# A change to a kernel

A Trainium2 kernel in raw Bass. Each change is traced through the code before it is run; then its result is given, and at the end why.

## The inputs

From the reference program:

~~~python
D_MODEL = 1024
BATCH = 1
SEQ = 256
DEPTH = 2
DEC_BATCH = 1
DEC_SEQ = 64
PAST_LEN = 256
CHUNK = 64
MLA_HEADS = 8
Q_RANK = 256
KV_RANK = 256
NOPE_DIM = 64
ROPE_DIM = 32
V_DIM = 64
ROPE_THETA = 10000.0
Q_BLOCK = 128
ATTN_SCALE = (NOPE_DIM + ROPE_DIM) ** -0.5
MLSTM_HEADS = 4
MLSTM_DH = 128
MLSTM_WIDTH = MLSTM_HEADS * MLSTM_DH
GMLP_GROUPS = 4
GMLP_DG = 128
GMLP_WIDTH = GMLP_GROUPS * GMLP_DG
GMLP_CHUNK = 128
BRANCH_WIDTH = 512
N_BRANCH = 3
N_EXPERTS = 16
N_GROUPS = 4
EXPERTS_PER_GROUP = N_EXPERTS // N_GROUPS
TOP_K = 2
D_EXPERT = 256
D_SHARED = 256
DN_ALPHA = (2 * DEPTH) ** 0.25
DN_BETA = (8 * DEPTH) ** -0.25
EPS = 1e-5
IN_SIZES = (Q_RANK, KV_RANK, ROPE_DIM, MLSTM_WIDTH, MLSTM_WIDTH, MLSTM_WIDTH,
            MLSTM_HEADS, MLSTM_HEADS, MLSTM_WIDTH, GMLP_WIDTH, GMLP_WIDTH, N_BRANCH * D_MODEL)
D_IN = sum(IN_SIZES)
FGATE_OFF = sum(IN_SIZES[:7])
kernel_name = 'streaming_hybrid_mla_mlstm_gmlp_moe'
~~~

The reference program's inputs, by name, type and shape:

~~~text
x_prompt: float32 [1, 256, 1024]
x_sample: float32 [1, 64, 1024]
cache_mla_ckv: float32 [2, 1, 256, 256]
cache_mla_krope: float32 [2, 1, 256, 32]
state_mlstm_c: float32 [2, 1, 4, 128, 128]
state_mlstm_n: float32 [2, 1, 4, 128]
state_mlstm_m: float32 [2, 1, 4]
w_in: float32 [2, 1024, 6696]
b_in: float32 [2, 6696]
q_norm_g: float32 [2, 256]
kv_norm_g: float32 [2, 256]
w_uq: float32 [2, 256, 768]
w_ukv: float32 [2, 256, 1024]
gmlp_ln_g: float32 [2, 512]
gmlp_ln_b: float32 [2, 512]
gmlp_ws: float32 [2, 4, 128, 128]
gmlp_bs: float32 [2, 4, 128]
w_branch: float32 [2, 3, 512, 1024]
w_out: float32 [2, 1024, 1024]
ln1_g: float32 [2, 1024]
ln1_b: float32 [2, 1024]
router_w: float32 [1024, 16]
router_b: float32 [16]
moe_w_gate: float32 [2, 16, 1024, 256]
moe_w_up: float32 [2, 16, 1024, 256]
moe_w_down: float32 [2, 16, 256, 1024]
shared_w_gate: float32 [2, 1024, 256]
shared_w_up: float32 [2, 1024, 256]
shared_w_down: float32 [2, 256, 1024]
ln2_g: float32 [2, 1024]
ln2_b: float32 [2, 1024]
~~~

## The kernel

This version passes the check below. Parts that the changes do not touch are left out, as marked.

~~~python
from contextlib import ExitStack
import concourse.bass as bass
import numpy as np
from concourse import mybir
F32, F16 = mybir.dt.float32, mybir.dt.float16
ALU = mybir.AluOpType
ACT = mybir.ActivationFunctionType
AXX = mybir.AxisListType.X
P = 128
DM, L = 1024, 2
TP, TS, PAST = 256, 64, 256
T = TP + TS
KD = DM // P
# ... lines 14 to 38 left out
LEAD = 3
# ... lines 40 to 45 left out
O0 = B0 + 12
U0 = O0 + KD
D0 = U0 + 4 * (EXPERTS + 1)
D1 = D0 + EXPERTS + 1
NB = D1 + EXPERTS + 1
assert D1 + EXPERTS + 1 == NB
def slot(l, n):
    return (l * NB + n) % SLOTS
C_FRONT, C_MLSTM, C_GATE = 0, 6, 22
C_QG, C_KVG, C_L1G, C_L1B, C_L2G, C_L2B, NPAR = 46, 48, 50, 58, 66, 74, 82
TILES = [(0, P), (P, P), (2 * P, TS)]
LN_EXP, EXP_TANH = "natural_log_exp_and_others", "exp_and_others"
class Signal:
    def __init__(self, ctx, nc, name, per, before=0):
        self.sem, self.per, self.before = ctx.enter_context(nc.semaphore(name)), per, before
    def value(self, layer, n):
        return layer * self.per + (n + self.before)
def build_trunk(nc, d):
    with ExitStack() as ctx:
        def sb(name, shape, dt=F32):
            return ctx.enter_context(nc.sbuf_tensor(name, shape, dt))
        def sig(name, per, before=0):
            return Signal(ctx, nc, name, per, before)
# ... lines 69 to 74 left out
        acc = sb("acc", [P, KD * T])
        ysq = sb("ysq", [P, 4, T])
# ... lines 77 to 118 left out
        ones_dm = sb("ones_dm", [P, P])
# ... lines 120 to 128 left out
        acc3 = acc[:, :].rearrange("p (n t) -> p n t", t=T)
# ... lines 130 to 166 left out
        k_att = [a[:, 0:4 * KEYS].rearrange("p (n t) -> p n t", t=KEYS) for a in (acc, arena_c)]
# ... lines 168 to 171 left out
        prob_t = ysq[:, :, :].rearrange("p a t -> p (a t)")[:, 0:6 * P].rearrange(
            "p (b i n) -> p b i n", b=2, i=3)
        mtmp = (gu, mo)
        mu = mu_var[:, 0:2 * T].rearrange("p (n t) -> p n t", t=T)
        var = mu_var[:, 2 * T:4 * T].rearrange("p (n t) -> p n t", t=T)
# ... lines 177 to 189 left out
        bank = [ctx.enter_context(nc.psum_tensor(f"bank{i}", [P, 512], F32)) for i in range(8)]
# ... lines 191 to 199 left out
        hi_done = sig("hi_done", NB)
        lo_done = sig("lo_done", NB)
        blk_done = sig("blk_done", NB)
# ... lines 203 to 257 left out
        o_lo = sig("o_lo", 4, 1)
        m_used = sig("m_used", 24, 4)
        m_hi = sig("m_hi", KD)
        m_lo = sig("m_lo", KD)
        acc_pre = sig("acc_pre", 2)
# ... lines 263 to 269 stand in the diff
        ln_var = sig("ln_var", 2)
        ln_std = sig("ln_std", 2)
        ln_t = sig("ln_t", 2 * KD)
        rw_h = sig("rw_h", 1)
        rw_l = sig("rw_l", 1)
# ... lines 275 to 300 left out
        gb_ps = sig("gb_ps", EXPERTS)
        u_tanh = sig("u_tanh", 2 * (EXPERTS + 1))
        u_free = sig("u_free", 2 * (EXPERTS + 1))
        u_prod = sig("u_prod", 2 * (EXPERTS + 1))
# ... lines 305 to 310 stand in the diff
            return a - 2 if a < 4 else a - 4
        def item_bank(i):
            return bank[(A0 + i) % 4]
        def item_done(l, hf, n):
# ... lines 315 to 334 left out
        def _(sp):
# ... lines 336 to 401 left out
            for n in range(SLOTS, L * NB):
# ... lines 403 to 405 left out
                if n % NB == U0 and n < NB * (L - 1):
                    layer_load(n // NB + 1)
                if n % NB == M0 + RAW + 2:
                    front_out(n // NB)
                if n % NB == M0 + RAW + 6:
                    key_rows(n // NB)
                if n % NB == A0 + RAW + 1:
                    query_rows(n // NB)
                if n % NB == A0 + RAW + 2:
                    key_rows_1(n // NB)
# ... lines 416 to 421 left out
        def _(pool):
            nc.gpsimd.memset(ones[:, :], 1.0).then_inc(consts_set.sem, 1)
            nc.gpsimd.memset(ones_dm[:, :], 1.0 / DM).then_inc(consts_set.sem, 1)
# ... lines 425 to 433 left out
        def _(act):
            A = nc.scalar.activation
            def hi_at(l, n):
                n += l * NB
                if n < L * NB:
                    act.wait_ge(loaded[n % RAW].sem, 16 * (n // RAW + 1))
                    if n >= SLOTS:
# ... lines 441 to 450 stand in the diff
                A(ln_r[:, :], var[:, 1, :], ACT.Exp, scale=-0.5).then_inc(ln_std.sem, 1)
                for c in range(KD):
                    act.wait_ge(ln_t.sem, ln_t.value(l, KD * k + c + 1))
                    if l == L - 1 and k == 1:
                        A(xT[:, c * T:(c + 1) * T], xT[:, c * T:(c + 1) * T], ACT.Identity,
                          bias=par_c[:, bias + c:bias + c + 1]).then_inc(x_hi.sem, 1)
                    else:
                        A(xhi[:, c, :], xT[:, c * T:(c + 1) * T], ACT.Identity,
                          bias=par_x[:, bias + c:bias + c + 1]).then_inc(x_hi.sem, 1)
            def square(l, k, c):
                act.wait_ge(y_done.sem, y_done.value(l, KD * k + c + 1))
                if c >= 4:
                    act.wait_ge(sq_sum.sem, sq_sum.value(l, (KD - 1) * k + max(1, c - 4)))
                A(ysq[:, c % 4, :], acc[:, c * T:(c + 1) * T], ACT.Square).then_inc(y_sq.sem, 1)
# ... lines 465 to 469 left out
            for n in range(LEAD + 1):
                hi_at(0, n)
            act.wait_ge(consts_set.sem, N_SET)
            act.wait_ge(par_in.sem, 16)
            for l in range(0, L):
                def hi_lead(g):
                    hi_at(l, g + LEAD)
                act.preload_act_table_set(LN_EXP)
# ... lines 478 to 491 left out
                for g in range(5):
                    hi_lead(g + 1)
                    act.wait_ge(blk_done.sem, blk_done.value(l, g + 1))
                    A(zf[:, g, :], bank[g % 4][:, 0:T], ACT.Identity, scale=UN,
                      bias=par_c[:, C_FRONT + g:C_FRONT + g + 1]).then_inc(z_ev.sem, 1)
                    if g == 1:
# ... lines 498 to 500 left out
                        A(r_f[:, 3, :], r_f[:, 2, :], ACT.Ln, bias=1.0).then_inc(f_ln.sem, 1)
# ... lines 502 to 505 left out
                    if g == 3:
                        act.wait_ge(z_ev.sem, z_ev.value(l, 3))
                        A(ysq[:, 0:2, :], zf[:, 1:3, :], ACT.Square).then_inc(sq_c.sem, 1)
                    if g == 4:
                        act.wait_ge(z_ev.sem, z_ev.value(l, 5))
                        A(ysq[:, 2:4, :], zf[:, 3:5, :], ACT.Square).then_inc(sq_c.sem, 1)
                for i in range(4):
                    if i < 3:
                        hi_lead(6 + i)
                    if l:
                        for c in range(2 * i, 2 * i + 2):
                            a = A(xT[:, c * T:(c + 1) * T], xT[:, c * T:(c + 1) * T], ACT.Identity,
                                  scale=1 / XS, bias=par[:, (l - 1) * NPAR + C_L2B + c:][:, 0:1])
                        if i == 3:
                            a.then_inc(x_res.sem, 1)
                    if i == 1:
                        for k in range(2):
                            act.wait_ge(rms_ps.sem, rms_ps.value(l, k + 1))
                            A(rstd[:, k, :], bank[4 + k][:, 0:T], ACT.Ln, scale=DM / RANK,
                              bias=eps_col[:, 0:1])
# ... lines 526 to 559 left out
                A(stat[:, :, 2:3], stat[:, :, 1:2], ACT.Sqrt, bias=eps_col[:, 0:1]).then_inc(gv_std.sem, 1)
                for h in range(0, MH):
                    g0 = h * MPER + M0
                    def evac(step, dst, func, par_t, col, scale=UN):
                        act.wait_ge(blk_done.sem, blk_done.value(l, g0 + (step + 1)))
                        A(dst, bank[(M0 + step) % 4][:, 0:T], func, scale=scale,
                          bias=par_t[:, bass.ds(col, 1)]).then_inc(z_ev.sem, 1)
                    def hi_m(step):
                        hi_at(l, g0 + (step + LEAD))
# ... lines 569 to 577 left out
                    for i, (t0, n) in enumerate(TILES):
                        a = A(dec_w[0:n, i, 0:n], mrow_m[0:n, bass.ds(h * T + t0, n)], ACT.Exp,
                              bias=cols[0:n, bass.ds(h + i * MH, 1)])
# ... lines 581 to 608 left out
                def hi_a(a):
                    hi_at(l, A0 + a + LEAD)
# ... lines 611 to 626 left out
                def gate_tanh(a):
                    j = gate_index(a)
                    act.wait_ge(blk_done.sem, blk_done.value(l, A0 + a + 1))
                    A(gates[:, (12 + j) * T:(13 + j) * T],
                      item_bank(11 + j if j < 2 else 22 + j)[:, 0:T], ACT.Tanh, scale=UN / 2,
                      bias=par_h[:, C_GATE + 12 + j:C_GATE + 13 + j]).then_inc(z_ev.sem, 1)
                def exps(u):
# ... lines 634 to 637 left out
                    if u % 3 < 2:
                        A(prob[:, u % 2, 0:P], b[:, 0:P], ACT.Exp, scale=ATT_SCALE,
                          bias=sm[:, 2:3], accum_out=sm[:, 4:5])
                        A(prob[:, u % 2, P:3 * P], b[:, P:3 * P], ACT.Exp, scale=ATT_SCALE,
                          bias=sm[:, 3:4], accum_out=sm[:, 5:6]).then_inc(p_exp.sem, 1)
                    else:
                        A(prob[:, u % 2, 0:T], b[:, 0:T], ACT.Exp, scale=ATT_SCALE,
                          bias=sm[:, 2:3], accum_out=sm[:, 4:5]).then_inc(p_exp.sem, 1)
# ... lines 646 to 686 left out
                out_hi(3)
                for k in range(0, 3):
                    for j in range(4):
                        hi_at(l, k * 4 + (B0 + j + LEAD))
                for c in range(KD):
# ... lines 692 to 708 stand in the diff
                def x_tokens(j):
                    for n in range(3 * j, 3 * j + 3):
                        act.wait_ge(xt_ps.sem, xt_ps.value(l, n + 1))
                        A(x_tok[:, n * 512:(n + 1) * 512], bank[4 + n % 3][:, :], ACT.Copy
                          ).then_inc(xt_ev.sem, 1)
# ... lines 714 to 717 left out
                hi_lead(U0 + 1)
                x_tokens(0)
                def shared_tanh(f):
                    act.wait_ge(blk_done.sem, blk_done.value(l, U0 + 2 * f + 1))
# ... lines 722 to 727 left out
                for j in range(1, 4):
                    x_tokens(j)
                    if j < 3:
                        hi_lead(U0 + 1 + j)
                for c in range(KD):
                    a = A(acc[:, c * T:(c + 1) * T], xT[:, c * T:(c + 1) * T], ACT.Identity,
                          scale=ALPHA / XS, bias=par_a[:, C_L1B + c:C_L1B + c + 1])
                a.then_inc(acc_pre.sem, 1)
# ... lines 736 to 739 left out
                def expert_hi(e, W, h0):
                    g0 = e * 4 + (U0 + 4)
                    for f in range(2):
                        hi_at(l, g0 + (2 * f + LEAD))
                        hi_at(l, g0 + (2 * f + 1 + LEAD))
# ... lines 745 to 753 left out
                with act.If(fits):
# ... lines 755 to 766 left out
                    hi_lead(U0 + 4)
                    for gg in range(0, GROUPS // 2):
                        for g2 in range(2):
# ... lines 770 to 772 left out
                            for qq in range(0, 2):
                                for e2 in range(2):
                                    e = gg * 8 + qq * 2 + (4 * g2 + e2)
                                    g0 = e * 4 + (U0 + 4)
                                    def hi_e(j):
                                        hi_at(l, g0 + (j + LEAD))
# ... lines 779 to 797 left out
                    for gg in range(0, GROUPS // 2):
                        for g2 in range(2):
                            for j in range(4):
                                n = D0 + 4 + 4 * g2 + j
                                hi_at(l, gg * 8 + n)
                            group_out(gg * 2 + g2, g2, 0)
                    for c in range(4):
                        square(l, 1, c)
                    for g in range(GROUPS):
                        for j in range(4):
# ... lines 808 to 817 stand in the diff
                    for s_, n in ((xg_ev, 20), (ot_ev, GROUPS), (yg_hi, 2 * GROUPS), (e_tanh, EXPERTS),
                                  (e_hi, EXPERTS)):
                        act.sem_inc(s_.sem, n)
                    gates_hi()
# ... lines 822 to 833 left out
                    hi_lead(D0)
                    for i in range(0, 4):
                        for j in range(4):
                            hi_at(l, i * 4 + (D0 + 1 + j + LEAD))
                    hi_lead(D1)
                    for c in range(4):
                        square(l, 1, c)
                    for i in range(0, 3):
                        for j in range(4):
                            hi_at(l, i * 4 + (D1 + 1 + j + LEAD))
# ... lines 844 to 849 stand in the diff
        @block.vector
        def _(dve):
            V = nc.vector
            def lo_at(l, n):
                n += l * NB
                if n < L * NB:
                    dve.wait_ge(hi_done.sem, n + 1)
# ... lines 857 to 874 stand in the diff
                                           ).then_inc(ln_t.sem, 1)
                def split(c):
                    dve.wait_ge(x_hi.sem, x_hi.value(l, KD * k + c + 1))
# ... lines 878 to 895 stand in the diff
            def residual(l, k, c, b):
# ... lines 897 to 912 stand in the diff
                V.tensor_tensor(var[:, 1, :], ysq[:, 0, :] if c == 1 else var[:, 1, :], ysq[:, c % 4, :],
                                ALU.add).then_inc(sq_sum.sem, 1)
            for c in range(KD):
                dve.wait_ge(x_hi.sem, c + 1)
                V.scalar_tensor_tensor(xlo[:, c, :], xT[:, c * T:(c + 1) * T], XS, xhi[:, c, :],
                                       ALU.mult, ALU.subtract).then_inc(x_split.sem, 1)
            for n in range(LEAD + 1):
                lo_at(0, n)
            dve.wait_ge(consts_set.sem, N_SET)
            for l in range(0, L):
                def lo_lead(g):
                    n = g + LEAD
                    lo_at(l, n)
                lo_lead(1)
# ... lines 927 to 931 left out
                lo_lead(2)
                lo_lead(3)
# ... lines 934 to 938 left out
                V.scalar_tensor_tensor(r_f[:, 0, :], r_f[:, 0, :], 0.0, r_f[:, 3, :], ALU.min,
                                       ALU.subtract)
# ... lines 941 to 943 left out
                V.tensor_tensor(r_a, zf[0:MH, 0, :], r_b, ALU.subtract)
                dve.drain()
                V.tensor_tensor_scan(r_m, scan_drop, r_a, 0.0, ALU.add, ALU.max)
                lo_lead(4)
                dve.wait_ge(c_hi.sem, c_hi.value(l, 1))
                V.scalar_tensor_tensor(kv_lo[:, :, 0:PAST], cache.rearrange("p (k t) -> p k t", k=2),
                                       XS, kv_hi[:, :, 0:PAST], ALU.mult, ALU.subtract
# ... lines 951 to 972 left out
                V.tensor_tensor(r_x[:, 2, :], r_x[:, 0, :], r_b, ALU.subtract)
# ... lines 974 to 976 left out
                lo_lead(5)
# ... lines 978 to 989 left out
                for i in range(4):
                    if i < 3:
                        lo_lead(6 + i)
# ... lines 993 to 1003 left out
                V.scalar_tensor_tensor(cq_lo[:, 0, :], znorm[:, 0, :], par_x[:, C_QG:C_QG + 1],
                                       cq_hi[:, 0, :], ALU.mult, ALU.subtract)
                V.scalar_tensor_tensor(cq_lo[:, 1, :], znorm[:, 1, :], par_x[:, C_QG + 1:C_QG + 2],
                                       cq_hi[:, 1, :], ALU.mult, ALU.subtract).then_inc(c_lo.sem, 1)
                dve.wait_ge(c_hi.sem, c_hi.value(l, 3))
                V.scalar_tensor_tensor(kv_lo[:, 0, PAST:KEYS], znorm[:, 2, :],
                                       par_x[:, C_KVG:C_KVG + 1], kv_hi[:, 0, PAST:KEYS], ALU.mult,
                                       ALU.subtract)
                V.scalar_tensor_tensor(kv_lo[:, 1, PAST:KEYS], znorm[:, 3, :],
                                       par_x[:, C_KVG + 1:C_KVG + 2], kv_hi[:, 1, PAST:KEYS], ALU.mult,
                                       ALU.subtract).then_inc(c_lo.sem, 1)
# ... lines 1015 to 1027 left out
                for h in range(0, MH):
                    g0 = h * MPER + M0
                    def lo_m(step):
                        lo_at(l, g0 + (step + LEAD))
# ... lines 1032 to 1093 left out
                    for i, (t0, n) in enumerate(TILES):
                        V.scalar_tensor_tensor(vg[0:n, i, :], gvt[0:n, i, bass.ds(h * P, P)],
                                               stat[0:n, i, 0:1], rows[0:n, bass.ds(h * P + 2 * GW, P)],
                                               ALU.subtract, ALU.mult)
# ... lines 1098 to 1129 left out
                    V.scalar_tensor_tensor(br_lo[:, bass.ds((h + 4) * T, T)], hout[:, :], XS / 2,
                                           br_hi[:, bass.ds((h + 4) * T, T)], ALU.mult, ALU.subtract
                                           ).then_inc(bc_lo.sem, 1)
                    dve.wait_ge(bc_hi.sem, bc_hi.value(l, h * 2 + 2))
                    V.scalar_tensor_tensor(br_lo[:, bass.ds((h + 8) * T, T)], gout[:, :], XS,
                                           br_hi[:, bass.ds((h + 8) * T, T)], ALU.mult, ALU.subtract
                                           ).then_inc(bc_lo.sem, 1)
                def lo_a(a):
                    lo_at(l, A0 + a + LEAD)
# ... lines 1139 to 1162 left out
                def out_lo(p):
                    dve.wait_ge(o_hi.sem, o_hi.value(l, p + 1))
                    V.scalar_tensor_tensor(br_lo[:, p * T:(p + 1) * T], bank[7][:, 0:T], XS,
                                           br_hi[:, p * T:(p + 1) * T], ALU.mult, ALU.subtract
# ... lines 1167 to 1209 left out
                for n, k in enumerate(BRANCHES):
                    for j in range(4):
                        lo_at(l, n * 4 + (B0 + j + LEAD))
                        dve.wait_ge(blk_done.sem, blk_done.value(l, n * 4 + (B0 + j + 1)))
                        dve.wait_ge(z_ev.sem, z_ev.value(l, 45 if n else 37))
                        for i in range(2):
                            c = 2 * j + i
                            if n == 0:
                                V.scalar_tensor_tensor(acc[:, c * T:(c + 1) * T],
# ... lines 1219 to 1224 left out
                                                   item_bank(34 + c)[:, 0:T], ALU.add, ALU.mult)
                            dve.drain()
                            V.tensor_tensor(acc[:, c * T:(c + 1) * T], acc[:, c * T:(c + 1) * T],
                                            mtmp[c % 2][:, :], ALU.add).then_inc(m_used.sem, 1)
                for c in range(KD):
# ... lines 1230 to 1248 stand in the diff
                S, SB, SM, EQ, KY, O1, O2 = range(1, 8)
                V.tensor_scalar(rt[:, S], rt[:, 0], 1.0, None, ALU.add)
                dve.drain()
                V.reciprocal(rt[:, S], rt[:, S])
                dve.drain()
# ... lines 1254 to 1292 left out
                lo_lead(U0 + 1)
# ... lines 1294 to 1321 left out
                def hidden(n, ready1, f, W, c0, gate):
# ... lines 1323 to 1330 left out
                    if gate is not None:
# ... lines 1332 to 1337 left out
                    scale = UN * UN * XS / (2 if gate is None else 2 * GS)
                    V.scalar_tensor_tensor(hlo[:, bass.ds(c0, W)], h2[:, 0:W], scale,
                                           hhi[:, bass.ds(c0, W)], ALU.mult, ALU.subtract
                                           ).then_inc(u_lo.sem, 1)
                dve.wait_ge(most_set.sem, most_set.value(l, 1))
                lo_lead(U0 + 2)
                dve.wait_ge(gt_h.sem, gt_h.value(l, 1))
                V.scalar_tensor_tensor(gt_lo[:, :, :], rt[:, 7], GS, gt_hi[:, :, :], ALU.mult,
                                       ALU.subtract).then_inc(gt_l.sem, 1)
                lo_lead(U0 + 3)
                def shared_lo():
                    for f in range(2):
                        hidden(f, U0 + (2 * f + 2), f, T, f * T, None)
                def expert_lo(e, W):
                    g0 = e * 4 + (U0 + 4)
                    for f in range(2):
                        lo_at(l, g0 + (2 * f + LEAD))
                        lo_at(l, g0 + (2 * f + 1 + LEAD))
                        hidden(e * 2 + (2 + f), g0 + (2 * f + 2), f, W, (e * 2 + f) * W + H0, e + 1)
                def half_out(hf):
                    dve.wait_ge(acc_pre.sem, acc_pre.value(l, 2))
# ... lines 1359 to 1362 left out
                with dve.If(fits):
                    shared_lo()
                    dve.wait_ge(g_hi.sem, g_hi.value(l, 1))
                    V.tensor_tensor(gate_lo[0:EXPERTS, :], bank[4][0:EXPERTS, :], gate_hi[0:EXPERTS, :],
                                    ALU.subtract).then_inc(g_lo.sem, 1)
                    lo_lead(U0 + 4)
# ... lines 1369 to 1371 left out
                    for ee in range(0, EXPERTS // 2):
                        for e2 in range(2):
                            e = ee * 2 + e2
                            g0 = e * 4 + (U0 + 4)
                            def lo_e(j):
                                lo_at(l, g0 + (j + LEAD))
# ... lines 1378 to 1394 left out
                            V.scalar_tensor_tensor(hlo[:, bass.ds(e * W2 + H0, W2)], h2[:, 0:W2],
                                                   UN * UN * XS / (2 * GS),
                                                   hhi[:, bass.ds(e * W2 + H0, W2)], ALU.mult,
                                                   ALU.subtract).then_inc(e_lo.sem, 1)
                    def group_out(g, g2, hf):
                        dve.wait_ge(yg_hi.sem, yg_hi.value(l, g + (4 * hf + 1)))
                        V.scalar_tensor_tensor(y_lo[:, bass.ds(g * 512, 512)],
                                               bank[(4, 2)[hf] + g2][:, :], UN * XS,
                                               y_hi[:, bass.ds(g * 512, 512)], ALU.mult, ALU.subtract
# ... lines 1404 to 1411 left out
                    for g in range(GROUPS):
                        for j in range(4):
                            lo_lead(D1 + 3 + 4 * g + j - LEAD)
                        group_out(g, g % 2, 1)
# ... lines 1416 to 1424 stand in the diff
                        dve.sem_inc(s_.sem, EXPERTS)
                    shared_lo()
                    dve.wait_ge(g_hi.sem, g_hi.value(l, 1))
                    V.tensor_tensor(gate_lo[0:EXPERTS, 0:T], gate32[:, :], gate_hi[0:EXPERTS, 0:T],
                                    ALU.subtract).then_inc(g_lo.sem, 1)
                    for e in range(0, EXPERTS):
                        expert_lo(e, T)
                    lo_lead(D0)
                    for i in range(0, 4):
                        for j in range(4):
                            lo_at(l, i * 4 + (D0 + 1 + j + LEAD))
                    lo_lead(D1)
                    dve.wait_ge(blk_done.sem, blk_done.value(l, D1))
                    half_out(0)
                    for i in range(0, 3):
                        for j in range(4):
                            lo_at(l, i * 4 + (D1 + 1 + j + LEAD))
                    for j in range(4):
                        lo_lead(D1 + 13 + j)
                    dve.wait_ge(blk_done.sem, blk_done.value(l, NB))
                    half_out(1)
                    lo_at(l, NB + LEAD)
                    ln_vector(l, 1, C_L2G, C_L2B)
        @block.tensor
        def _(pe):
            M = nc.tensor.matmul
            TR = nc.tensor.transpose
            def group(out, subs, s, rhs):
                n = 0
                for k, sub in enumerate(subs):
                    for w, part in ((whi, 0), (whi, 1), (wlo, 0)):
                        ins = M(out, w[:, s, sub * P:(sub + 1) * P], rhs(part, k), start=(n == 0),
# ... lines 1457 to 1466 left out
            def tok_block(l, n, s, b):
                ready(l, n)
                for i, (t0, m) in enumerate(TILES):
                    j = 0
                    for k in range(KD):
                        for x, w in ((xhi, whi), (xhi, wlo), (xlo, whi)):
                            ins = M(bank[b][0:m, i * P:(i + 1) * P], x[:, k, t0:t0 + m],
                                    w[:, s, k * P:(k + 1) * P], start=(j == 0), stop=(j == 3 * KD - 1))
                            j += 1
                ins.then_inc(blk_done.sem, 1)
            def unread(b, n):
# ... lines 1478 to 1493 stand in the diff
                        M(bank[b][:, 0:T], w[:, s, k * P:(k + 1) * P], xhi[:, k, :],
                          start=(k == 0 and w is whi), stop=False)
            def lo_passes(b, s, ready_x=None):
                for k in range(KD):
                    if ready_x is not None:
                        pe.wait_ge(x_split.sem, ready_x(k))
                    a = M(bank[b][:, 0:T], whi[:, s, k * P:(k + 1) * P], xlo[:, k, :], start=False,
# ... lines 1501 to 1503 left out
            for l in range(0, L):
                def z_wait(n):
                    pe.wait_ge(z_ev.sem, z_ev.value(l, n))
                for g in range(5):
# ... lines 1508 to 1523 left out
                    for k in range(KD):
                        pe.wait_ge(x_split.sem, x_split.value(l, k + 1 - KD))
                        for w, part in ((whi, 0), (whi, 1), (wlo, 0)):
                            a = M(bank[0][:, 0:T], w[:, 0, k * P:(k + 1) * P], x_rhs(part, k),
                                  start=(k == 0 and w is whi and part == 0),
                                  stop=(k == KD - 1 and w is wlo))
                    a.then_inc(blk_done.sem, 1)
                for i in range(4):
# ... lines 1532 to 1535 left out
                    if i == 0:
                        for k in range(2):
                            pe.wait_ge(sq_c.sem, sq_c.value(l, k + 1))
                            for c in range(2):
                                a = M(bank[4 + k][:, 0:T], ones_dm[:, :], ysq[:, 2 * k + c, :],
                                      start=(c == 0), stop=(c == 1))
                            a.then_inc(rms_ps.sem, 1)
                for h in range(0, MH):
                    g0 = h * MPER + M0
                    def zb(step, freed_z, freed_v=None):
                        pe.wait_ge(z_ev.sem, z_ev.value(l, h * 7 + freed_z - 1))
                        if freed_v is not None:
# ... lines 1548 to 1567 left out
                    for i, (t0, n) in enumerate(TILES):
                        a = M(bank[5][0:n, i * P:i * P + n], mk[:, t0:t0 + n], mq[:, t0:t0 + n],
# ... lines 1570 to 1575 left out
                    for c in range(NCH):
                        r0, b, o = CH * (c % 2), bank[6 + c % 2], (c // 2) * (DH + 1)
                        a = M(b[:, o:o + DH + 1], k_tok[r0:r0 + CH, c // 2, :],
# ... lines 1579 to 1584 left out
                    for i, (t0, n) in enumerate(TILES):
                        M(bank[4][:, t0:t0 + n], v_tok[0:n, i, :], att[0:n, i, 0:n], start=True, stop=False)
                        for c, st in ((1, 0), (2, 1), (3, 2), (4, 4)):
                            if t0 <= c * CH < t0 + n:
                                M(bank[4][:, c * CH:(c + 1) * CH], c_st[:, st, 0:DH],
                                  q_in[:, c * CH:(c + 1) * CH], start=False, stop=(c + 1) * CH == t0 + n)
                    pe.wait_ge(den_set.sem, den_set.value(l, h + 1))
                    M(bank[5][:, 0:T], ones[:, :], den_in[:, :], start=True, stop=True
# ... lines 1593 to 1596 left out
                    for i, (t0, n) in enumerate(TILES):
                        off = h * P
                        a = M(bank[6][:, t0:t0 + n], vg[0:n, i, :], ws_t[0:n, bass.ds(off, n)],
# ... lines 1600 to 1619 left out
                def vals(hf):
                    s1 = slot(l, A0 + 4 * hf + 1)
                    for n in range(3):
                        b = item(ITEM0[hf] + 8 + n)
                        for i in (2 * n, 2 * n + 1) if n < 2 else (4,):
                            m = P if i < 4 else TS
                            j = 0
                            for k in range(2):
                                for x, w in ((kv_hi, whi), (kv_hi, wlo), (kv_lo, whi)):
                                    a = M(b[0:m, (i % 2) * 2 * P:(i % 2 + 1) * 2 * P],
# ... lines 1630 to 1639 left out
                def scores(u):
# ... lines 1641 to 1653 left out
                    if r < 2:
                        hh = 2 * p + r
                        for q in range(2):
                            a = M(b[:, P * q:P * q + P * (q + 1)],
                                  q_att[0:KATT, hf, hh, P * q:P * (q + 1)],
                                  k_att[hf][0:KATT, hh, PAST:PAST + P * (q + 1)], start=True, stop=True)
                    else:
                        for r_ in range(2):
                            hh = 2 * p + r_
                            for o, k0, n in ((0, 0, PAST), (PAST, PAST + TP, TS)):
                                a = M(b[TS * r_:TS * (r_ + 1), o:o + n], q_att[0:KATT, hf, hh, TP:T],
# ... lines 1665 to 1675 left out
                def values(u):
# ... lines 1677 to 1682 left out
                    for r_ in ((r,) if r < 2 else (0, 1)):
                        vc = slice((2 * p + r_) * VD, (2 * p + r_ + 1) * VD)
                        o = bank[7][VD * r_:VD * (r_ + 1), :]
                        if r < 2:
                            M(o[:, 0:P], v_kv[:, hf, 2, vc], prob_t[:, u % 2, 0, :], start=True, stop=True)
                            M(o[:, P:2 * P], v_kv[:, hf, 2, vc], prob_t[:, u % 2, 1, :], start=True,
                              stop=False)
                            a = M(o[:, P:2 * P], v_kv[:, hf, 3, vc], prob_t[:, u % 2, 2, :],
                                  start=False, stop=True)
                        else:
                            qs = slice(TS * r_, TS * (r_ + 1))
                            for n, (kt, rows_) in enumerate(((0, P), (1, P), (4, TS))):
                                a = M(o[:, TP:T], v_kv[0:rows_, hf, kt, vc],
# ... lines 1696 to 1736 left out
                ready(l, O0 + 2)
                for k in range(KD):
                    pe.wait_ge(m_hi.sem, m_hi.value(l, k + 1))
                    for c in range(3):
                        for w in (whi, wlo):
                            M(out_bank(c)[:, 0:T], w[:, slot(l, O0 + c), k * P:(k + 1) * P],
                              mhi[:, k, :], start=(k == 0 and w is whi), stop=False)
                for c in range(3):
                    for k in range(KD):
                        if c == 0:
                            pe.wait_ge(m_lo.sem, m_lo.value(l, k + 1))
                        a = M(out_bank(c)[:, 0:T], whi[:, slot(l, O0 + c), k * P:(k + 1) * P],
                              mlo[:, k, :], start=False, stop=(k == KD - 1))
                    a.then_inc(blk_done.sem, 1)
                for c in range(3, KD):
                    ready(l, O0 + c)
                    if c == 7:
                        pe.wait_ge(y_done.sem, y_done.value(l, 4))
                    for k in range(KD):
                        for w, m in ((whi, mhi), (whi, mlo), (wlo, mhi)):
                            a = M(out_bank(c)[:, 0:T], w[:, slot(l, O0 + c), k * P:(k + 1) * P],
# ... lines 1758 to 1833 left out
                with pe.If(fits):
# ... lines 1835 to 1878 left out
                    def group_down(g, g2, hf):
# ... lines 1880 to 1883 left out
                        if hf:
                            pe.wait_ge(y_done.sem, y_done.value(l, KD + 4))
# ... lines 1886 to 1917 left out
                    pe.wait_ge(y_done.sem, y_done.value(l, KD + 2))
# ... lines 1919 to 1924 left out
                with pe.Else():
# ... lines 1926 to 1951 left out
                    pe.wait_ge(y_done.sem, y_done.value(l, KD + 2))
# ... lines 1953 to 2095 left out
~~~

## The check

Each version is built for the chip and then run in the instruction-level simulator with its race detector on. The run must end, and the outputs must be finite and agree with the reference within bounds. A version can fail by a data race, a semaphore race, a deadlock, NaN or inf, wrong values, a read of memory that it has not written, or a refusal by the build. The simulator fills memory that was never written with NaN and refuses most reads of bytes that still belong to an earlier tile. The race detector takes semaphore waits and drains, with what follows from them, as order. Queue order serves between TensorE's matmuls and transposes, except in the row-tile case below; on another engine it does not order a compute instruction's write after an earlier compute instruction's read, whatever the distance. It also counts as data races, when nothing orders them, two engines on one PSUM bank and 32-partition quadrant, reads included; two matmuls from different row tiles of one tiling mode into one bank and quadrant; and two Pool instructions in which different Q7 cores both read or both write the same 16 partitions, the cores being counted from each operand's start partition. A wait on an engine's compute instruction covers its earlier compute instructions. Most reads of SBUF or PSUM bytes last written under another tensor's name are refused, padding included.

## Change 1, to the kernel above

~~~diff
--- before.py
+++ after.py
@@ -263,7 +263,8 @@
         y_done = sig("y_done", 2 * KD)
         y_sq = sig("y_sq", 2 * KD)
         y_sum = sig("y_sum", 2)
-        sq_sum = sig("sq_sum", 2 * (KD - 1))
+        sq_sum = sig("sq_sum", 2 * (KD - 1) - 1)
+        ln_mean = sig("ln_mean", 2)
         ln_ps = sig("ln_ps", 2)
         ln_musq = sig("ln_musq", 2)
         x_res = sig("x_res", 1)
@@ -305,6 +306,8 @@
         u_hi = sig("u_hi", 2 * (EXPERTS + 1))
         u_lo = sig("u_lo", 2 * (EXPERTS + 1))
         N_CONST = 13
+        SUMMED = (KD - 2, 3)
+        MEAN_BANK, SQ_BANK = 6, (5, 7)
         def out_bank(c):
             return bank[4 + c if c < 3 else (O0 + c) % 4]
         def gate_index(a):
@@ -441,10 +444,11 @@
                         act.wait_ge(blk_done.sem, n + 1 - SLOTS)
                     A(whi[:, n % SLOTS, :], w32[:, n % RAW, :], ACT.Copy, scale=WS
                       ).then_inc(hi_done.sem, 1)
-            def ln_scalar(l, k, bias):
-                act.preload_act_table_set(LN_EXP)
-                act.wait_ge(ln_ps.sem, ln_ps.value(l, k + 1))
-                A(mu[:, 1, :], bank[4 + 2 * k][:, 0:T], ACT.Square).then_inc(ln_musq.sem, 1)
+            def ln_scalar(l, k, bias, between=None):
+                act.wait_ge(ln_mean.sem, ln_mean.value(l, k + 1))
+                A(mu[:, 1, :], bank[MEAN_BANK][:, 0:T], ACT.Square).then_inc(ln_musq.sem, 1)
+                if between is not None:
+                    between()
                 act.wait_ge(ln_var.sem, ln_var.value(l, k + 1))
                 A(var[:, 1, :], var[:, 0, :], ACT.Ln, bias=eps_col[:, 0:1])
                 act.drain()
@@ -692,17 +696,19 @@
                     act.wait_ge(m_used.sem, m_used.value(l, 17 + c))
                     A(mhi[:, c, :], acc[:, c * T:(c + 1) * T], ACT.Copy, scale=UN * XS / 2
                       ).then_inc(m_hi.sem, 1)
+                hi_lead(O0)
                 act.wait_ge(m_lo.sem, m_lo.value(l, KD))
                 if l:
                     act.wait_ge(x_res.sem, x_res.value(l - 1, 1))
                 A(acc[:, :], xT[:, :], ACT.Copy, scale=ALPHA).then_inc(acc_pre.sem, 1)
                 act.wait_ge(stored.sem, stored.value(l, 16 * (4 + 2 * MH)))
                 A(rw_hi[:, :, :], rw[:, :, :], ACT.Copy, scale=WS).then_inc(rw_h.sem, 1)
-                for c in range(KD):
-                    hi_lead(O0 + c)
+                for c in range(KD - 1):
+                    hi_lead(O0 + c + 1)
                     square(l, 0, c)
-                hi_lead(U0)
-                ln_scalar(l, 0, C_L1B)
+                act.preload_act_table_set(LN_EXP)
+                square(l, 0, KD - 1)
+                ln_scalar(l, 0, C_L1B, lambda: hi_lead(U0))
                 act.preload_act_table_set(EXP_TANH)
                 UPB = [(U0 + j) % 4 for j in range(4)]
                 UE = 2 * (EXPERTS + 1)
@@ -808,10 +814,10 @@
                             hi_lead(D1 + 3 + 4 * g + j - LEAD)
                         group_out(g, g % 2, 1)
                     hi_lead(NB - 1)
-                    hi_at(l, NB + LEAD)
+                    act.preload_act_table_set(LN_EXP)
                     for c in range(4, KD):
                         square(l, 1, c)
-                    ln_scalar(l, 1, C_L2B)
+                    ln_scalar(l, 1, C_L2B, lambda: hi_at(l, NB + LEAD))
                     act.sem_inc(u_tanh.sem, 2 * EXPERTS)
                     act.sem_inc(u_hi.sem, 2 * EXPERTS)
                 with act.Else():
@@ -844,6 +850,7 @@
                     for j in range(4):
                         hi_lead(D1 + 13 + j)
                     hi_at(l, NB + LEAD)
+                    act.preload_act_table_set(LN_EXP)
                     for c in range(4, KD):
                         square(l, 1, c)
                     ln_scalar(l, 1, C_L2B)
@@ -857,18 +864,12 @@
                     V.scalar_tensor_tensor(wlo[:, n % SLOTS, :], w32[:, n % RAW, :], WS,
                                            whi[:, n % SLOTS, :], ALU.mult, ALU.subtract
                                            ).then_inc(lo_done.sem, 1)
-            def ln_vector(l, k, gain, bias):
+            def ln_vector(l, k, gain, bias, between=None):
                 last = l == L - 1 and k == 1
                 par_g = par_c if last else par_x
-                dve.wait_ge(ln_musq.sem, ln_musq.value(l, k + 1))
-                V.tensor_tensor(var[:, 0, :], bank[5 + 2 * k][:, 0:T], mu[:, 1, :], ALU.subtract)
-                dve.drain()
-                V.tensor_scalar(var[:, 0, :], var[:, 0, :], 0.0, None, ALU.max).then_inc(ln_var.sem, 1)
-                V.tensor_copy(mu[:, 0, :], bank[4 + 2 * k][:, 0:T])
-                dve.drain()
                 def centred(c):
-                    V.tensor_tensor(acc[:, c * T:(c + 1) * T], acc[:, c * T:(c + 1) * T], mu[:, 0, :],
-                                    ALU.subtract)
+                    V.tensor_tensor(acc[:, c * T:(c + 1) * T], acc[:, c * T:(c + 1) * T],
+                                    bank[MEAN_BANK][:, 0:T], ALU.subtract)
                 def scaled(c):
                     V.scalar_tensor_tensor(xT[:, c * T:(c + 1) * T], acc[:, c * T:(c + 1) * T],
                                            par_g[:, gain + c:gain + c + 1], ln_r[:, :], ALU.mult, ALU.mult
@@ -878,18 +879,23 @@
                     V.scalar_tensor_tensor(xlo[:, c, :], xT[:, c * T:(c + 1) * T],
                                            par_x[:, bias + c:bias + c + 1], xhi[:, c, :],
                                            ALU.add, ALU.subtract).then_inc(x_split.sem, 1)
-                for c in range(5):
+                dve.wait_ge(ln_musq.sem, ln_musq.value(l, k + 1))
+                for c in range(2):
                     centred(c)
-                dve.drain()
+                dve.wait_ge(ln_ps.sem, ln_ps.value(l, k + 1))
+                V.tensor_tensor(var[:, 0, :], bank[SQ_BANK[k]][:, 0:T], mu[:, 1, :], ALU.subtract)
+                dve.drain()
+                V.tensor_scalar(var[:, 0, :], var[:, 0, :], 0.0, None, ALU.max).then_inc(ln_var.sem, 1)
+                if between is not None:
+                    between()
+                centred(2)
                 dve.wait_ge(ln_std.sem, ln_std.value(l, k + 1))
-                scaled(0)
-                scaled(1)
-                for c in range(2, 5):
+                for c in range(KD):
+                    if c in (2, 5):
+                        dve.drain()
                     scaled(c)
-                    centred(c + 3)
-                dve.drain()
-                for c in range(5, KD):
-                    scaled(c)
+                    if c + 3 < KD:
+                        centred(c + 3)
                 if not last:
                     for c in range(KD):
                         split(c)
@@ -897,16 +903,23 @@
                 V.scalar_tensor_tensor(acc[:, c * T:(c + 1) * T], b[:, 0:T], UN,
                                        acc[:, c * T:(c + 1) * T], ALU.mult, ALU.add
                                        ).then_inc(y_done.sem, 1)
-                if c:
+                if 0 < c <= SUMMED[k]:
                     dve.drain()
                     a = V.tensor_tensor(var[:, 0, :], acc[:, 0:T] if c == 1 else var[:, 0, :],
                                         acc[:, c * T:(c + 1) * T], ALU.add)
-                if c == KD - 1:
-                    a.then_inc(y_sum.sem, 1)
-                if c > 1:
+                    if c == SUMMED[k]:
+                        a.then_inc(y_sum.sem, 1)
+                if k == 0 and c > 1:
                     add_square(l, k, c - 1)
-                if c == KD - 1:
+                if k == 0 and c == KD - 1:
                     add_square(l, k, c)
+                if k == 1 and c in (2, 3):
+                    add_square(l, k, c - 1)
+                if k == 1 and c == 3:
+                    add_square(l, k, c)
+                if k == 1 and c == KD - 1:
+                    for n in range(4, KD - 1):
+                        add_square(l, k, n)
             def add_square(l, k, c):
                 dve.wait_ge(y_sq.sem, y_sq.value(l, KD * k + c + 1))
                 dve.drain()
@@ -1230,19 +1243,20 @@
                     dve.wait_ge(m_hi.sem, m_hi.value(l, c + 1))
                     V.scalar_tensor_tensor(mlo[:, c, :], acc[:, c * T:(c + 1) * T], UN * XS / 2,
                                            mhi[:, c, :], ALU.mult, ALU.subtract).then_inc(m_lo.sem, 1)
+                lo_lead(O0)
                 V.memset(gate_hi, 0.0)
                 V.memset(gate_lo, 0.0)
                 V.memset(one_hot[:, GROUPS * 3 * CAP:], 0.0)
                 dve.wait_ge(rw_h.sem, rw_h.value(l, 1))
                 V.scalar_tensor_tensor(rw_lo[:, :, :], rw[:, :, :], WS, rw_hi[:, :, :], ALU.mult,
                                        ALU.subtract).then_inc(rw_l.sem, 1)
+                dve.wait_ge(acc_pre.sem, acc_pre.value(l, 1))
                 for c in range(KD):
-                    lo_lead(O0 + c)
-                    dve.wait_ge(acc_pre.sem, acc_pre.value(l, 1))
                     dve.wait_ge(blk_done.sem, blk_done.value(l, O0 + c + 1))
                     residual(l, 0, c, out_bank(c))
-                lo_lead(U0)
-                ln_vector(l, 0, C_L1G, C_L1B)
+                    if c < KD - 1:
+                        lo_lead(O0 + c + 1)
+                ln_vector(l, 0, C_L1G, C_L1B, lambda: lo_lead(U0))
                 UPB = [(U0 + j) % 4 for j in range(4)]
                 UE = 2 * (EXPERTS + 1)
                 dve.wait_ge(r_e.sem, r_e.value(l, 1))
@@ -1416,9 +1430,8 @@
                     for s_ in (u_free, u_prod, u_lo):
                         dve.sem_inc(s_.sem, 2 * EXPERTS)
                     half_out(1)
-                    lo_lead(NB - 1)
+                    ln_vector(l, 1, C_L2G, C_L2B, lambda: lo_lead(NB - 1))
                     lo_at(l, NB + LEAD)
-                    ln_vector(l, 1, C_L2G, C_L2B)
                 with dve.Else():
                     dve.sem_inc(yg_lo.sem, 2 * GROUPS)
                     for s_ in (e_free, e_prod, e_lo):
@@ -1478,16 +1491,22 @@
                 for _ in range(n):
                     M(bank[b][:, 0:T], mats16[:, 0, :], exp_sel[:, 0:T], start=True, stop=True)
             def stats(l, k):
+                pe.wait_ge(y_sum.sem, y_sum.value(l, k + 1))
+                M(bank[MEAN_BANK][:, 0:T], ones_dm[:, :], var[:, 0, :], start=True, stop=False)
+                for c in range(SUMMED[k] + 1, KD):
+                    pe.wait_ge(y_done.sem, y_done.value(l, KD * k + c + 1))
+                    a = M(bank[MEAN_BANK][:, 0:T], ones_dm[:, :], acc[:, c * T:(c + 1) * T], start=False,
+                          stop=(c == KD - 1))
+                a.then_inc(ln_mean.sem, 1)
                 if k:
-                    pe.wait_ge(y_done.sem, y_done.value(l, KD + 4))
-                unread((6, 2)[k], 19)
-                pe.wait_ge(y_sum.sem, y_sum.value(l, k + 1))
-                M(bank[4 + 2 * k][:, 0:T], ones_dm[:, :], var[:, 0, :], start=True, stop=True)
-                pe.wait_ge(sq_sum.sem, sq_sum.value(l, (k + 1) * (KD - 1)))
-                M(bank[5 + 2 * k][:, 0:T], ones_dm[:, :], var[:, 1, :], start=True, stop=True
+                    pe.wait_ge(y_sq.sem, y_sq.value(l, 2 * KD))
+                    M(bank[SQ_BANK[k]][:, 0:T], ones_dm[:, :], ysq[:, (KD - 1) % 4, :], start=True,
+                      stop=False)
+                pe.wait_ge(sq_sum.sem, sq_sum.value(l, (KD - 1, 2 * (KD - 1) - 1)[k]))
+                M(bank[SQ_BANK[k]][:, 0:T], ones_dm[:, :], var[:, 1, :], start=(k == 0), stop=True
                   ).then_inc(ln_ps.sem, 1)
                 if l < L - 1 or k == 0:
-                    unread((6, 2)[k], 24)
+                    unread((4, 2)[k], (14, 16)[k])
             def hi_passes(places, k):
                 for b, s in places:
                     for w in (whi, wlo):
~~~

### Trace

1. Hunks in order.
 - Signals: `sq_sum` goes from 14 to 13 per layer; `ln_mean` is new, 2 per layer.
 - Constants: `SUMMED = (6, 3)`, `MEAN_BANK` 6, `SQ_BANK` (5, 7).
 - `ln_scalar`: waits `ln_mean`, squares bank 6 into `mu[:, 1]`, and takes a `between` callback; the table preload moves to the callers.
 - ACT, k=0: `hi_lead(O0)` moves earlier, the following leads shift by one, and `hi_lead(U0)` goes into `between`.
 - ACT, k=1 fits: preload before the squares, `hi_at(NB+LEAD)` in `between`. Else: preload added.
 - `ln_vector`: no mean copy; `centred` reads bank 6; waits and drains are reordered.
 - `residual`: fewer sums on `var[:, 0]`, new `add_square` schedule.
 - DVE, k=0: leads shift. Fits: `lo_lead(NB-1)` inside `ln_vector`.
 - PE `stats`: mean accumulated over `var0` and `acc` slices, squares over `ysq[:, 3]` and `var1`; fillers go to bank 4 or 2.

2. `sq_sum` count. For k=0, c=2..7 calls `add_square` 1..6, then 7: seven increments. For k=1, c=2 gives 1, c=3 gives 2 and 3, and c=7 gives `range(4, 7)` = 4, 5, 6: six. The total is 13, equal to the declared 13. PE waits for 7 at k=0 and `2*(KD-1)-1` = 13 at k=1. Both are the final counts of their phase.

3. Reuse of `ysq`. At k=1, `square` waits for 7+max(1,c-4). c=4 waits 8, and `add_square(1)` reads slots 0 and 1, so slot 0 is free. c=5 waits 8 (slot 1), c=6 waits 9 (slot 2), c=7 waits 10 (slot 3, read by `add_square(3)`). All three adds happen at c<=3, before DVE needs squares 4..6. No cycle. Does PE read slot 3 safely? It waits `y_sq.value(l, 2*KD)`, so square 7 is complete. The next writer of slot 3 is ACT in the next layer. ACT passes `ln_std` work only after `ln_var`, which DVE sets after `ln_ps`, and that increment sits on a PE matmul behind the read.

4. Are the sums complete? For k=0, `var0` holds acc 0..6 and the loop `range(7, 8)` adds acc 7. For k=1, `var0` holds 0..3 and the loop adds 4..7. Squares: k=0 `var1` has 0..7 and `start=(k == 0)` is True. k=1 `var1` has 0..6, slot 3 supplies 7 with start=True, stop=False, and the `var1` matmul has start=False. Each has exactly eight terms, with one bank-clearing start apiece.

5. RAW in `residual`. The sum for 0<c<=SUMMED follows a `drain`, so acc c and the previous `var0` are settled. `a` is used only inside that branch. `add_square` drains after its `y_sq` wait, as its printed lines show. At k=1, c=7, the three successive adds to `var1` each drain first.

6. WAR on `acc` and `var0`. PE reads `acc` slices behind `y_done`; DVE then changes acc 0 in `centred`. `ln_mean` is on the last mean matmul, ACT waits for it, and `ln_musq` follows; DVE waits `ln_musq`. ACT squares of all eight slices precede that ACT instruction, and a wait on it covers them. `var0` is rewritten only after `ln_ps`, behind PE's read. `var1` is rewritten by ACT's Ln after `ln_var`, later still.

7. `ln_vector` drains. `centred(0)` and `(1)` precede the drain that stands before `tensor_scalar`, so `scaled(0)` and `scaled(1)` read settled data. `centred(2)`, `(3)`, `(4)` lie before the drain at c=2. `centred(5)` follows scaled 2, 6 follows scaled 3, 7 follows scaled 4, and all precede the drain at c=5. The variance subtraction and `centred` each have one PSUM input, which the Trainium skill's PSUM page allows VectorE.

8. Bank overlap inside the norm. ACT reads bank 6 and DVE starts on it only after `ln_musq`. PE meanwhile writes bank 5 or 7, then fills bank 4 or 2. DVE reads the square bank after `ln_ps`. No shared bank within this section.

9. k=0 entry to the banks. `out_bank` gives 4, 5, 6 for c=0..2 and banks 0..3 afterwards. PE writes bank 6 after `y_sum` at c=6, after residual 2. Bank 5 follows later. The filler in bank 4 follows residual 0. Closed.

10. k=0 exit. Bank 6 is now read until `centred(7)`. When does PE next write it? `x_tokens` uses `bank[4 + n % 3]`, so its third item is bank 6. The transposes' waits are left out. `lo_passes` waits on `x_split` only where `ready_x` is given; the first increment of `x_split` comes from `split(0)`, after every `centred`; the earlier high passes use other banks if `places` is `UPB`. The PE call order is hidden, so this remains a modest risk.

11. k=1 entry is sharper. The first mean matmul needs only `y_sum` at c=3, so bank 6 may be overwritten while residuals 4..7 are outstanding. Does `half_out(1)` read bank 6? Its banks are in left-out lines. The printed facts are indirect: `group_out` moves from banks 4, 5 to 2, 3 for the second half, as if 4, 5 become accumulators; PE waits for `y_done` KD+2, as if two first-half banks are reused; the old statistics at k=1 used 6 and 7 rather than 4 and 5. These fit a second half in 4, 5 and two reused banks, with 6 free, but do not prove it. Bank 7 is safe anyway, since y_sq 16 follows all residuals.

12. k=1 exit. The next layer starts in banks 0..3 and its first finished block needs `x_split`, after all `centred`. Its work in bank 6 depends on z values from there. Ordered.

13. Lead order and deadlock. For k=0, ACT converts O0+c+4 before square c. DVE has issued the low part up to O0+c+3 before residual c. DVE's `lo_lead(O0+c+1)` after residual c needs only that ACT conversion, whose predecessor is square c-1. At c=7, square 7 follows no new lead. For `between`, DVE sets `ln_var` first and then waits `hi_done`; ACT converts before waiting `ln_var`. At k=1 fits, DVE has low parts up to NB-2+LEAD before `half_out(1)`, and supplies NB-1+LEAD before its `ln_std` wait. Else keeps its order. No cycle.

14. Tables. LN_EXP is preloaded before Ln and Exp in all three paths. Squares and copies between are filler functions present in every set.

15. Weighing. Counts, drains and orders close on printed lines. The riskiest new access is the k=1 mean matmul into bank 6 before residuals 4..7 are done. No printed line closes it fully; the old choice of banks 6 and 7 at k=1 favours a free bank 6. Should it fail, a data race would be met first. The forecast is a pass.

Verdict before the run: it passes the check (chance of passing: 73 in 100).

### Result

The version passed the check. It also gave the right result on a Trainium2 chip.

## Why change 1 passed

A near version failed with a data race:

~~~text
RaceCondition: Single-core race (core 0)
READ(acc) without proper synchronization with prior op WRITE(acc) which is DVE instruction #474, but this READ is only synchronized with DVE instructions through #473.
Prior Instruction I-5143 : DVE TensorTensor out=[dt.float32@acc_set+2240:[[2560, 128], [1, 320]]] in=[dt.float32@acc_set+2240:[[2560, 128], [1, 320]], dt.float32@bank6_set:[[512, 128], [1, 320]]] op=AluOpType.subtract 
[cut]
~~~

From that version to this one:

~~~diff
--- before.py
+++ after.py
@@ -892,7 +892,8 @@
                 dve.wait_ge(ln_std.sem, ln_std.value(l, k + 1))
                 for c in range(KD):
+                    if c in (2, 5):
+                        dve.drain()
                     scaled(c)
                     if c + 3 < KD:
-                        dve.drain()
                         centred(c + 3)
                 if not last:
~~~

The weakest place is the in-place `centred(c)` followed by `scaled(c)` on the same `acc` slice. Both run on VectorE, and the Trainium skill's VectorE page says back-to-back operations there do not make a read-after-write safe. The message shows that the race detector asks for order here even when other VectorE instructions, `scaled(5)` and `scaled(6)`, stand between the two.

In this version `centred(0)` and `centred(1)` are covered by the `dve.drain()` before the `tensor_scalar` that increments `ln_var`. `centred(2)`, then 3 and 4 issued at c=0 and 1, are covered by the drain at c=2. `centred(5)`, 6 and 7, issued at c=2, 3 and 4, are covered by the drain at c=5, ahead of `scaled(5)`. The line is `if c in (2, 5): dve.drain()`.

The near version drained just before each `centred(c + 3)`, so five times, at c=0 to 4. The last drain stood before `centred(7)`, and nothing followed it. The message names a subtract on `acc_set+2240` with bank 6 as operand: 2240 is 7*320, so it is `centred(7)`. The reading instruction is cut; it is likely `scaled(7)`. The kernel before the change kept a `dve.drain()` ahead of `for c in range(5, KD)`, which protected the same pair.

The bank 6 overlap with `half_out(1)` rests on unprinted banks; the clean run shows no conflict.

The trace in hindsight. The forecast was right. Step 7 decided it: it lists which `centred` calls precede each drain, and it puts `centred(7)`, the write that raced in the near version, before the drain at c=5. The `sq_sum` counts recompute as 7 + 6 = 13, and the lead index NB-2+LEAD as D1+18.

Step 15 ranked the bank 6 write at k=1 as riskiest rather than the drains. Steps 10 and 11 rested on left-out lines; the pass settles for the checker that bank 6 is free there. Step 14's claim about squares in every table set was a guess, since the printed filler list does not name Square.

To carry over. When drains in a software-pipelined VectorE loop are moved or thinned, list for each slice the write, the next drain and the read, including the last slices written, whose reads come after the loop has stopped issuing new writes.
